# A change to a kernel

A Trainium2 kernel in Tile. Each change is traced through the code before it is run; then its result is given, and at the end why.

## The inputs

From the reference program:

~~~python
D_MODEL = 1024
BATCH = 1
SEQ = 512
DEPTH = 2
N_MIXERS = 2
N_S5_LAYERS = (DEPTH + 1) // 2
N_ATTN_LAYERS = DEPTH // 2
S5_GROUP = 16
S5_GROUPS = D_MODEL // S5_GROUP
S5_STATE = 64
S5_DT_MIN = 1e-3
S5_DT_MAX = 1e-1
S5_EIG_CLIP = -1e-4
ATTN_HEAD_DIM = 64
ATTN_HEADS = D_MODEL // (2 * ATTN_HEAD_DIM)
Q_BLOCK = 128
REL_BUCKETS = 32
REL_MAX_DIST = 128
D_FF = 2816
CONV_WIDTH = 3
NORM_EPS = 1e-6
SUBLN_EPS = 1e-5
kernel_name = "hybrid_s5_diffattn_convffn_encoder"
_drawn_inputs = setup_inputs
def setup_inputs(seed: int = 0) -> dict:
    key = jax.random.key(seed)
    ks = jax.random.split(key, 32)
    nA, nB = N_S5_LAYERS, N_ATTN_LAYERS
    G, P, C = S5_GROUPS, S5_STATE, S5_GROUP
    D, F, dh = D_MODEL, D_FF, ATTN_HEAD_DIM
    nrm = jax.random.normal
    f32 = jnp.float32
    lam_im_base = jnp.pi * jnp.arange(P, dtype=f32)
    return {
        "x": nrm(ks[0], (BATCH, SEQ, D), f32),
        "rel_bias": 0.5 * nrm(ks[1], (REL_BUCKETS, ATTN_HEADS), f32),
        "norm_mix_g": 1.0 + 0.02 * nrm(ks[2], (DEPTH, D), f32),
        "norm_ffn_g": 1.0 + 0.02 * nrm(ks[3], (DEPTH, D), f32),
        "final_norm_g": 1.0 + 0.02 * nrm(ks[4], (D,), f32),
        "s5_lambda_re": -0.5 + 0.01 * nrm(ks[5], (nA, 2, G, P), f32),
        "s5_lambda_im": lam_im_base + 0.01 * nrm(ks[6], (nA, 2, G, P), f32),
        "s5_log_step": jax.random.uniform(ks[7], (nA, 2, G), f32,
                                          minval=math.log(S5_DT_MIN), maxval=math.log(S5_DT_MAX)),
        "s5_b_re": nrm(ks[8], (nA, 2, G, P, C), f32) * (0.5 / C) ** 0.5,
        "s5_b_im": nrm(ks[9], (nA, 2, G, P, C), f32) * (0.5 / C) ** 0.5,
        "s5_c_re": nrm(ks[10], (nA, 2, G, C, P), f32) * (0.5 / P) ** 0.5,
        "s5_c_im": nrm(ks[11], (nA, 2, G, C, P), f32) * (0.5 / P) ** 0.5,
        "s5_d": nrm(ks[12], (nA, D), f32),
        "s5_glu_w": nrm(ks[13], (nA, D, D), f32) * D ** -0.5,
        "s5_glu_b": 0.01 * nrm(ks[14], (nA, D), f32),
        "attn_w_qkv": nrm(ks[15], (nB, D, 3 * D), f32) * D ** -0.5,
        "attn_lambda_q1": 0.1 * nrm(ks[16], (nB, dh), f32),
        "attn_lambda_k1": 0.1 * nrm(ks[17], (nB, dh), f32),
        "attn_lambda_q2": 0.1 * nrm(ks[18], (nB, dh), f32),
        "attn_lambda_k2": 0.1 * nrm(ks[19], (nB, dh), f32),
        "attn_subln_g": 1.0 + 0.02 * nrm(ks[20], (nB, 2 * dh), f32),
        "attn_w_o": nrm(ks[21], (nB, D, D), f32) * D ** -0.5,
        "ffn_w_up": nrm(ks[22], (DEPTH, D, 2 * F), f32) * D ** -0.5,
        "ffn_conv_w": nrm(ks[23], (DEPTH, CONV_WIDTH, 2 * F), f32) * CONV_WIDTH ** -0.5,
        "ffn_conv_b": 0.01 * nrm(ks[24], (DEPTH, 2 * F), f32),
        "ffn_w_down": nrm(ks[25], (DEPTH, F, D), f32) * F ** -0.5,
    }
def setup_inputs(seed=0):
    import zlib
    import numpy as np
    out = dict(_drawn_inputs(seed))
    spreads = {}
    factors = {'norm_ffn_g': 2.976,
     'final_norm_g': 24.284,
     's5_lambda_re': 200.0,
     's5_glu_b': 8.0,
     'attn_subln_g': 84.306,
     'ffn_conv_b': 4.931,
     's5_lambda_im': 24.32,
     's5_log_step': 25.515,
     's5_b_re': 33.728,
     's5_b_im': 33.56,
     's5_c_re': 33.704,
     's5_c_im': 33.4}
    for name, (base, spread) in spreads.items():
        noise = np.random.default_rng([zlib.crc32(name.encode()), seed]).standard_normal(out[name].shape)
        drawn = base * np.exp(spread * noise) if base else spread * noise
        out[name] = __import__('jax').numpy.asarray(drawn.astype(out[name].dtype))
    for name, factor in factors.items():
        out[name] = (out[name] * factor).astype(out[name].dtype)
    return out
~~~

## The kernel

This version passes the check below. Parts that the changes do not touch are left out, as marked.

~~~python
import math
from contextlib import ExitStack
import numpy as np
import concourse.bass as bass
import concourse.tile as tile
from concourse import mybir
from concourse._compat import with_exitstack
F32 = mybir.dt.float32
F32R = mybir.dt.float32r
I32 = mybir.dt.int32
AF = mybir.ActivationFunctionType
ALU = mybir.AluOpType
AX = mybir.AxisListType
PSUM = bass.MemoryType.PSUM
D = 1024
T = 512
NF = 22
LAMBDA_INIT = 0.8 - 0.6 * math.exp(-0.3 * 1)
EXP_C = [1.0 / math.factorial(k) for k in range(8)]
LOG2E = 1.4426950408889634
LN2_HI = 0.693359375
LN2_LO = -2.12194440e-4
MAGIC = 12582912.0
TWO_PI_1 = 6.28125
TWO_PI_2 = float(np.float32(np.round((2 * math.pi - 6.28125) * 2 ** 21) / 2 ** 21))
TWO_PI_3 = float(np.float32(2 * math.pi - 6.28125 - TWO_PI_2))
PI_CLAMP = 3.1415925
C_GLUB, C_MIX1, C_FFN0, C_FFN1, C_FIN, C_CW, C_CB, C_SUB = 0, 8, 16, 24, 32, 40, 304, 392
NVEC = 393
DBG = None
@with_exitstack
def trunk(ctx, tc, xs, xt, sp, bx, cx, sv, vec, lamv, biasw, wglu, wup, wdn, wv, wqk, wo, out):
    nc = tc.nc
    V, S, G, PE, SY = nc.vector, nc.scalar, nc.gpsimd, nc.tensor, nc.sync
    def pool(name, bufs, side=None, space=None):
        kw = dict(name=name, bufs=bufs, reuse_waits="tile")
        if side:
            kw["side"] = side
        if space:
            kw["space"] = space
        return tc.alloc_tile_pool(**kw)
    ctx.enter_context(tc.manual_schedule())
# ... lines 43 to 45 left out
    def arena(dt, shape, name):
        return ap_.tile(shape, dt, tag="A", name=name)
    u = hup.tile([128, 64, 64], F32, tag="hu", name="u")
    s5c = pool("s5c", 1, "left")
    spt = s5c.tile([128, 3, 64], F32, name="spt")
    cft = s5c.tile([128, 2, 2, 2, 32], F32, name="cft")
    prd = s5c.tile([128, 2, 2, 2, 32], F32, name="prd")
    sct = s5c.tile([128, 192], F32, name="sct")
    svt = s5c.tile([128, 64 + 16 + 16 + 128], F32, name="svt")
    ident = const.tile([128, 128], F32, name="ident")
    vect = const.tile([128, NVEC], F32, name="vect")
    izp = pool("iz", 1, "left")
    IZ = izp.tile([128, 64, 2, 2, 32], F32, name="IZ")
    syp = pool("syp", 4, "left")
    cpool = pool("cpool", 1, "right")
    cxt = cpool.tile([128, 2, 2048 + 16], F32, name="cxt")
    PR = cpool.tile([128, 8, 128], F32, name="PR")
    PI = cpool.tile([128, 8, 128], F32, name="PI")
    vs = pool("vs", 1, "right")
    bxt = arena(F32, [128, 2, 2048], "bxt")
    SY.dma_start(out=spt, in_=sp)
    SY.dma_start(out=svt, in_=sv[:, 0:224])
    for i in range(4):
        SY.dma_start(out=u[:, 16 * i:16 * i + 16], in_=xs[:, 1024 * i:1024 * i + 1024])
    SY.dma_start(out=ident, in_=sv[:, 224:352])
    SY.dma_start(out=bxt, in_=bx)
    SY.dma_start(out=cxt, in_=cx)
    SY.dma_start(out=vect, in_=vec)
    gnu = svt[:, 0:64]
    dq = svt[:, 64:80]
    dmask = svt[:, 80:96]
    bd = svt[:, 96:224]
    ones = const.tile([128, 1], F32, name="ones")
    V.memset(ones, 1.0)
    warm = s5c.tile([128, 1], F32, name="warm")
    S.activation(warm, ones, AF.Sin)
    units = [(wglu[i], 2048) for i in range(4)]
    def ffn_units(l):
        us = [(wup[l, j], 2048) for j in range(12)]
        us += [(wdn[l, m], 1408) for m in range(8)]
        us += [(wup[l, j], 2048) for j in range(12, 22)]
        us += [(wdn[l, 8 + m], 1408) for m in range(8)]
        return us
# ... lines 89 to 93 left out
    class WStream:
        def __init__(self):
            self.raw, self.hl, self.nd, self.ns, self.cur = {}, {}, 0, 0, -1
        def dma(self):
            i = self.nd
            if i < len(units):
                src, n = units[i]
                r = self.rawp.tile([128, 2048], F32, tag="raw", name=f"raw{i}")
                SY.dma_start(out=r[:, 0:n], in_=src)
                self.raw[i] = r
                self.nd += 1
        def split(self, half, parts="hl", eng=V):
            i = self.ns
            if i >= len(units):
                return
            n = units[i][1]
            if half == 0 and "h" in parts:
                self.hl[i] = (
                    self.whl.tile([128, 2048], F32R, tag="hi", name=f"hi{i}"),
                    self.whl.tile([128, 2048], F32R, tag="lo", name=f"lo{i}"),
                )
            h0, h1 = (0, n // 256 * 128) if half == 0 else (n // 256 * 128, n)
            hi, lo = self.hl[i]
            if "h" in parts:
                S.activation(hi[:, h0:h1], self.raw[i][:, h0:h1], AF.Copy)
            if "l" in parts:
                eng.tensor_tensor(lo[:, h0:h1], self.raw[i][:, h0:h1], hi[:, h0:h1].bitcast(F32), op=ALU.subtract)
                if half == 1:
                    del self.raw[i]
                    self.ns += 1
        def start(self):
            self.cur += 1
            while self.nd < min(self.cur + 3, len(units)):
                self.dma()
            return self.hl.pop(self.cur)
    ws = WStream()
    def rsqrt(dst, src, tmp, iters=3, V=V):
        V.tensor_scalar(dst.bitcast(I32), src.bitcast(I32), -0.5, 1597463007.0, op0=ALU.mult, op1=ALU.add)
        for _ in range(iters):
            V.tensor_tensor(tmp, dst, dst, op=ALU.mult)
            if V is G:
                V.tensor_tensor(tmp, tmp, src, op=ALU.mult)
                V.tensor_scalar(tmp, tmp, -0.5, 1.5, op0=ALU.mult, op1=ALU.add)
                V.tensor_tensor(dst, dst, tmp, op=ALU.mult)
                continue
            V.scalar_tensor_tensor(tmp, tmp, -0.5, src, op0=ALU.mult, op1=ALU.mult)
            V.scalar_tensor_tensor(dst, tmp, 1.5, dst, op0=ALU.add, op1=ALU.mult)
    def chains(*gens):
        live = list(gens)
        while live:
            for g in list(live):
                try:
                    next(g)
                except StopIteration:
                    live.remove(g)
# ... lines 149 to 153 left out
    def tmp(n=64):
        o = nxt[0]
        nxt[0] += n
        assert nxt[0] <= 4096
        return tsc[:, o:o + n]
    ssp = ps1.tile([128, 512], F32, tag="k", name="ssp", bufs=2)
    for i in range(4):
        S.activation(sq[:, 1024 * i:1024 * i + 1024], uf[:, 1024 * i:1024 * i + 1024], AF.Square)
    for i in range(8):
        PE.matmul(ssp, lhsT=bd, rhs=sq[:, 512 * i:512 * i + 512], start=(i == 0), stop=(i == 7))
    def gain(g0, g1):
        for gi in range(g0, g1):
            S.activation(u[:, gi], u[:, gi], AF.Copy, scale=gnu[:, gi:gi + 1])
    for c in range(3, 8):
        ug = u[:, 8 * c:8 * c + 8]
        G.tensor_tensor(ug, ug, gnu[:, 8 * c:8 * c + 8].unsqueeze(2).to_broadcast([128, 8, 64]), op=ALU.mult)
    lre, lim, lst = spt[:, 0], spt[:, 1], spt[:, 2]
    def vexp(dst, z):
# ... lines 172 to 174 left out
        V.tensor_scalar(n, z, LOG2E, MAGIC, op0=ALU.mult, op1=ALU.add)
        yield
        V.tensor_scalar(n, n, MAGIC, None, op0=ALU.subtract)
        yield
        V.scalar_tensor_tensor(r, n, -LN2_HI, z, op0=ALU.mult, op1=ALU.add)
        yield
        V.scalar_tensor_tensor(r, n, -LN2_LO, r, op0=ALU.mult, op1=ALU.add)
        yield
        V.tensor_scalar(p, r, EXP_C[7], None, op0=ALU.mult)
        yield
        for k in range(6, 0, -1):
            V.scalar_tensor_tensor(p, p, EXP_C[k], r, op0=ALU.add, op1=ALU.mult)
            yield
        V.tensor_scalar(r.bitcast(I32), n, 127.0, 8388608.0, op0=ALU.add, op1=ALU.mult)
        yield
        V.scalar_tensor_tensor(dst, p, 1.0, r, op0=ALU.add, op1=ALU.mult)
# ... lines 191 to 193 left out
    def ch_den():
        V.tensor_scalar(lre, lre, -1e-4, None, op0=ALU.min)
        yield
        V.tensor_tensor(q1, lre, lre, op=ALU.mult)
        yield
        V.tensor_tensor(q2, lim, lim, op=ALU.mult)
        yield
        V.tensor_tensor(den, q1, q2, op=ALU.add)
        yield
        V.reciprocal(den, den)
        yield
    def ch_ang():
        V.tensor_tensor(ang, step, lim, op=ALU.mult)
# ... lines 207 to 209 left out
        V.tensor_scalar(nn, nn, MAGIC, None, op0=ALU.subtract)
# ... lines 211 to 218 left out
        S.activation(sh, rr, AF.Sin, scale=0.5)
# ... lines 220 to 224 left out
        V.tensor_tensor(cs, sh, sh, op=ALU.mult)
# ... lines 226 to 228 left out
    def ch_mag():
        V.tensor_tensor(zz, step, lre, op=ALU.mult)
        yield
        yield from vexp(mag, zz)
# ... lines 233 to 235 left out
    PRh = s5c.tile([128, 9, 64], F32, name="PRh")
    PIh = s5c.tile([128, 9, 64], F32, name="PIh")
# ... lines 238 to 247 left out
        V.tensor_tensor(v[0], ar, br, op=ALU.mult)
        yield
        V.tensor_tensor(v[1], ai, bi, op=ALU.mult)
        yield
        V.tensor_tensor(v[2], ar, bi, op=ALU.mult)
        yield
        V.tensor_tensor(v[3], ai, br, op=ALU.mult)
        yield
        V.tensor_tensor(orr, v[0], v[1], op=ALU.subtract)
        yield
        V.tensor_tensor(oi, v[2], v[3], op=ALU.add)
        yield
    def pk(k, n=1):
        if n == 1:
            return PRh[:, k], PIh[:, k]
        return [x[:, k:k + 1].to_broadcast([128, n, 64]) for x in (PRh, PIh)]
# ... lines 264 to 268 left out
        V.tensor_tensor(q1, nr, lre, op=ALU.mult)
# ... lines 270 to 272 left out
        V.tensor_tensor(q2, nr, lim, op=ALU.mult)
        yield
        V.tensor_tensor(q1, q1, q3, op=ALU.add)
        yield
        V.tensor_tensor(q4, q4, q2, op=ALU.subtract)
# ... lines 278 to 283 left out
    def ch_p():
        yield from cmul(*pk(2), *pk(1), *pk(1), 1, alt=1)
        yield from cmul(*pk(4), *pk(2), *pk(2), 1, alt=1)
# ... lines 287 to 292 left out
    F = {}
    def ftab(g4):
        if g4 == 0:
            f = F[g4] = vs.tile([128, 2, 2, 8, 16], F32, name="F0")
        else:
            f = F[g4] = ps1.tile([128, 2, 2, 8, 16], F32, tag="F", name="F", bufs=2)
# ... lines 299 to 311 left out
    rst = s5c.tile([128, 64], F32, name="rst")
    def tok():
        ss, ms, rt = tmp(), tmp(), tmp()
        V.tensor_reduce(ss, ssp.rearrange("p (g j) -> p j g", j=64), axis=AX.X, op=ALU.add)
        G.tensor_scalar(ms, ss, 1.0 / D, 1e-6, op0=ALU.mult, op1=ALU.add)
        rsqrt(rst, ms, rt, V=G)
    def unorm(c):
        ub = u[:, 8 * c:8 * c + 8]
        G.tensor_tensor(ub, ub, rst.unsqueeze(1).to_broadcast([128, 8, 64]), op=ALU.mult)
    ddg = vs.tile([128, 16, 16], F32, name="ddg")
# ... lines 322 to 331 left out
    KF = syp.tile([128, 64, 16], F32, tag="yy", name="KF")
    KB = syp.tile([128, 64, 16], F32, tag="yy", name="KB")
    Xb, Yb = (bxt[:, i].rearrange("p (d c) -> p d c", c=16) for i in range(2))
    X1, X2 = (cxt[:, i, 0:2048].rearrange("p (d c) -> p d c", c=16) for i in range(2))
    def bc(x, d0):
        return x[:, d0:d0 + 8].unsqueeze(2).to_broadcast([128, 8, 8, 16])
    def kbc(tab):
        return tab.rearrange("p k d -> p d k").unsqueeze(3).to_broadcast([128, 8, 8, 16])
    W = []
    def wbuild():
        for b4 in range(4):
            wt = arena(F32, [128, 2, 16, 8, 16], f"W{b4}")
            W.append(wt)
            for hf in range(2):
                for dr in range(2):
                    d0 = dr * 64 + (2 * b4 + hf) * 8
                    dst = wt[:, dr, hf * 8:hf * 8 + 8]
                    w2 = cpool.tile([128, 8, 8, 16], F32, tag="w2", name="w2", bufs=1)
# ... lines 350 to 375 left out
    def in_mm(b, vts):
        p2, dr = divmod(b, 2)
        if b < 15:
            ips = ps1.tile([128, 4, 2, 64], F32, tag="ips", name="ips", bufs=1)
        else:
            ips = ps1.tile([128, 8, 2, 64], F32, tag="vb2", name="ips", bufs=1)[:, 0:4]
# ... lines 382 to 393 left out
    def kt(p2, kq):
        ktp = ps1.tile([128, 2, 2, 128], F32, tag="k", name="ktp", bufs=2)
        for dr in range(2):
            for q in range(2):
                PE.transpose(ktp[:, dr, q], kq[:, dr, q], ident)
        for dr, kk in ((0, KF), (1, KB)):
            S.copy(
                kk[:, p2 * 8:p2 * 8 + 8].rearrange("p (q i) c -> p q i c", q=2),
                ktp[:, dr].rearrange("p q (i c) -> p q i c", c=32)[:, :, :, 0:16],
            )
    vtt, kqs = {}, {}
    kps = None
    def vmul(b):
        p2, dr = divmod(b, 2)
        f = F[p2 // 2]
        fl = (p2 % 2) * 8
        vb = vs.tile([128, 8, 8, 16], F32, tag="vb", name="vb", bufs=4)
        V.tensor_tensor(vb, bc(Xb, dr * 64 + p2 * 8), kbc(f[:, dr, 0, :, fl:fl + 8]), op=ALU.mult)
        return vb, f[:, dr, 1, :, fl:fl + 8]
    vnext = vmul(0)
    for b in range(19):
        p2, dr = divmod(b, 2)
        if b < 16:
            d0 = dr * 64 + p2 * 8
            vb, f2 = vnext
            vb2 = ps1.tile([128, 8, 8, 16], F32, tag="vb2", name="vb2", bufs=1)
# ... lines 420 to 424 left out
        for q in range(2):
            if b < 16:
                last = b == 15 and q == 1
                vtp = ps1.tile([128, 4, 128], F32, tag="F" if last else "vtp", name="vtp", bufs=2 if last else 1)
                for i in range(4):
                    PE.transpose(vtp[:, i], vb[:, q * 4 + i].rearrange("p k c -> p (k c)"), ident)
                vt = vs.tile([128, 4, 128], F32, tag="vt", name="vt", bufs=4)
# ... lines 432 to 438 left out
        if b < 16:
            if dr == 0:
                kps = ps1.tile([128, 2, 2, 128], F32, tag="k", name="kps", bufs=2)
# ... lines 442 to 452 left out
            if dr == 1:
                kq = vs.tile([128, 2, 2, 128], F32, tag="kq", name="kq", bufs=2)
# ... lines 455 to 476 left out
    TT = tp.tile([128, 8, 64, 16], F32, name="TT")
    for t in range(8):
        SY.dma_start(out=TT[0:16 * (t + 1), t], in_=KF[16 * (7 - t):128])
# ... lines 480 to 483 left out
    acc = [s5c.tile([128, 2, 32], F32, name=f"acc{i}") for i in range(2)]
    def intra(bk):
        yp = ps2.tile([128, 4, 8, 16], F32, tag="yp", name="yp", bufs=8)
        yb[bk] = yp
        for pl in range(4):
            for e in range(2):
                gi = (bk * 4 + pl) * 2 + e
                PE.matmul(yp[64 * e:64 * e + 64, pl], lhsT=u[:, gi], rhs=TT[:, :, gi], start=(pl == 0), stop=False,
                          skip_group_check=True)
    NB, NH = 8, 6
    ys = [s5c.tile([128, 4, 8, 16], F32, name=f"ys{i}") for i in range(8 - NB)]
# ... lines 495 to 500 left out
    St = syp.tile([128, 8, 2, 2, 32], F32, tag="yy", name="St")
    V.memset(St[:, 0], 0.0)
    def out_half(bk, half, dr):
        yp = yb[bk]
        j0 = 32 * half
        for pl in range(4):
            pr = bk * 4 + pl
            for e in range(2):
                gl = (pr % 8) * 2 + e
                r0 = 64 * e + j0
                PE.matmul(yp[r0:r0 + 32, pl], lhsT=IZ[:, j0:j0 + 32, dr, e, pr], rhs=W[pr // 8][:, dr, gl],
                          start=False, stop=True, skip_group_check=True, tile_position=(0, r0))
    S.activation(warm, ones, AF.Gelu_apprx_tanh)
    def states(St, b8, dr):
        for e in range(2):
            for ri in range(2):
                src = St[64 * e:64 * e + 64, :, dr, ri]
                if dr == 0:
                    dst = IZ[64 * ri:64 * ri + 64, b8:b8 + 8, dr, e]
                else:
                    dst = IZ[64 * ri:64 * ri + 64, 56 - b8:64 - b8, dr, e]
                    src = src[:, ::-1]
                (V.tensor_copy if b8 == 56 and dr == 1 else S.copy)(dst, src)
    for s in range(64):
        sl = s % 8
        cur = St[:, sl]
        if s < 63:
            if sl == 7:
                Sn = syp.tile([128, 8, 2, 2, 32], F32, tag="yy", name="St")
# ... lines 530 to 558 left out
    ws.rawp = pool("raw", 2, "right")
    ws.whl = pool("whl", 2, "right")
    ws.dma()
    ws.dma()
    gx = [None, None]
    def ghl(m):
        i = (m % 4) * 2 + m // 4
        t = gx[i // 4]
        return t[:, i % 4, 0], t[:, i % 4, 1]
    Yt = {}
    def out_fin(bk):
        if bk >= NB:
            yb[bk] = ps2.tile([128, 4, 8, 16], F32, tag="yp", name="yp", bufs=8)
            for pl in range(4):
                pr = bk * 4 + pl
                for dr in range(2):
                    for e in range(2):
                        PE.matmul(yb[bk][64 * e:64 * e + 64, pl], lhsT=IZ[:, :, dr, e, pr],
                                  rhs=W[pr // 8][:, dr, (pr % 8) * 2 + e], start=(pl + dr == 0), stop=True,
                                  skip_group_check=True)
        else:
            if bk == 0:
                out_half(0, 1, 0)
# ... lines 582 to 585 left out
        if bk % 2 == 0:
            Yt[bk // 2] = syp.tile([128, 8, 8, 16], F32, tag="yy", name="Y")
        Y = Yt[bk // 2]
        dst = Y[:, :, (bk % 2) * 4:(bk % 2) * 4 + 4]
        src = yb.pop(bk).rearrange("p r t c -> p t r c")
        if bk >= NB:
            V.tensor_tensor(dst, src, ys[bk - NB].rearrange("p r t c -> p t r c"), op=ALU.add)
        else:
            V.tensor_copy(dst, src)
    def gelu(blk):
        Y = Yt.pop(blk)
        if blk % 2 == 0:
            gx[blk // 2] = arena(F32R, [128, 4, 2, 512], f"gx{blk}")
        for e in range(2):
            tr = ps2.tile([128, 64, 8], F32, tag="yp", name="tr", bufs=8)
            for t in range(8):
                PE.transpose(tr[:, :, t], Y[64 * e:64 * e + 64, t].rearrange("p r c -> p (r c)"),
                             ident[64 * e:64 * e + 64, 64 * e:64 * e + 64])
            gt = gtp.tile([128, 512], F32, tag="gt", name="gt")
            S.activation(gt, tr.rearrange("p j t -> p (j t)"), AF.Gelu_apprx_tanh)
            ghi, glo = ghl(e * 4 + blk)
            S.activation(ghi, gt, AF.Copy)
            V.tensor_tensor(glo, gt, ghi.bitcast(F32), op=ALU.subtract)
    gtp = pool("gt", 2, "left")
    ws.split(0, eng=G)
    ws.split(1, eng=G)
    for bk in range(8):
        out_fin(bk)
# ... lines 614 to 620 left out
    h = hup.tile([128, 8, 512], F32, tag="hu", name="h")
    for i in range(2):
        SY.dma_start(out=h[:, 4 * i:4 * i + 4], in_=xt[:, 2048 * i:2048 * i + 2048].rearrange("p (m t) -> p m t", t=512))
    ps2.release()
    syp.release()
# ... lines 626 to 629 left out
    xhi = xnp.tile([128, 8, 512], F32R, name="xhi")
    xlo = xnp.tile([128, 8, 512], F32R, name="xlo")
    psd = [None]
    def mm3(ps, wh, wl, xh, xl, first, last):
        PE.matmul(ps, lhsT=wh, rhs=xh, start=first, stop=False)
        PE.matmul(ps, lhsT=wh, rhs=xl, start=False, stop=False)
        PE.matmul(ps, lhsT=wl, rhs=xh, start=False, stop=last)
    ssum = [None]
    pend = []
    def settle():
        for f in pend:
            f()
        pend.clear()
    def norm_part(m, gcol, first, split=True):
        settle()
        if split:
            gc = vect[:, gcol + m:gcol + m + 1]
            S.activation(xhi[:, m], h[:, m], AF.Copy, scale=gc)
            pend.append(lambda: V.scalar_tensor_tensor(
                xlo[:, m], h[:, m], gc, xhi[:, m].bitcast(F32), op0=ALU.mult, op1=ALU.subtract))
        sqt = wk.tile([128, 512], F32, tag="sqt", name="sqt", bufs=2)
        S.activation(sqt, h[:, m], AF.Square)
        if first:
            ssum[0] = wk.tile([128, 512], F32, tag="ssum", name="ssum", bufs=1)
            G.tensor_copy(ssum[0], sqt)
        else:
            G.tensor_tensor(ssum[0], ssum[0], sqt, op=ALU.add)
    def rstd_stat(src, n, eps, V=V):
        st = psd[0].tile([128, 512], F32, tag="aux", name="st", bufs=1)
        for q in range(4):
            PE.matmul(st[:, q:q + 1], lhsT=src[:, 128 * q:128 * q + 128], rhs=ones, start=True, stop=True)
        t3 = wk.tile([128, 3, 4], F32, tag="t3", name="t3", bufs=2)
        if V is G:
            S.activation(t3[:, 0], st[:, 0:4], AF.Copy, bias=eps, scale=1.0 / n)
        else:
            V.tensor_scalar(t3[:, 0], st[:, 0:4], 1.0 / n, eps, op0=ALU.mult, op1=ALU.add)
        rsqrt(t3[:, 1], t3[:, 0], t3[:, 2], V=V)
        return t3[:, 1]
    def rstd_bcast(rt, n):
        rp = psd[0].tile([128, 512], F32, tag="aux", name="rp", bufs=1)
        for q in range(4):
            PE.matmul(rp[:, 128 * q:128 * q + 128], lhsT=rt[:, q:q + 1].to_broadcast([128, 128]), rhs=ident,
                      start=True, stop=True)
        rb = wk.tile([128, 512], F32, tag="rb" if n == D else "ssum", name="rb", bufs=1)
        S.copy(rb, rp)
        return rb
    psd[0] = pool("ps3", 1, space=PSUM)
    gl = pool("glu", 1, "left")
    lamt = gl.tile([128, 4, 64], F32, name="lamt")
    S.dma_start(out=lamt, in_=lamv)
    lt = gl.tile([128, 2, 64], F32, name="lt")
    lsum = gl.tile([128, 4], F32, name="lsum")
# ... lines 682 to 685 left out
    nlam = const.tile([128, 1], F32, name="nlam")
    V.tensor_tensor(nlam, lsum[:, 3:4], lsum[:, 2:3], op=ALU.subtract)
    V.tensor_scalar(nlam, nlam, -LAMBDA_INIT, None, op0=ALU.add)
    gsub = const.tile([128, 1], F32, name="gsub")
    V.tensor_scalar(gsub, vect[:, C_SUB:C_SUB + 1], 1.0 - LAMBDA_INIT, None, op0=ALU.mult)
    hb = gl.tile([128, 8], F32, name="hb")
    V.tensor_scalar(hb, vect[:, C_GLUB:C_GLUB + 8], 0.5, None, op0=ALU.mult)
    korder = [0, 4, 1, 5, 2, 6, 3, 7]
    gsum = []
    def gate_sum(m):
        gsum.append(gl.tile([128, 512], F32, tag="gs", name="gs", bufs=2))
        G.tensor_tensor(gsum[-1], *(x.bitcast(F32) for x in ghl(m)), op=ALU.add)
    gate_sum(0)
    for un in range(4):
        wh, wl = ws.start()
        for ml in range(2):
            m = 2 * un + ml
            ws.split(ml, "h")
            gs = gsum.pop()
            if m < 7:
                gate_sum(m + 1)
            ps = psd[0].tile([128, 512], F32, tag="mm", name="ps", bufs=6)
            for ki, k in enumerate(korder):
                ghi, glo = ghl(k)
                o = (ml * 8 + k) * 128
                mm3(ps, wh[:, o:o + 128], wl[:, o:o + 128], ghi, glo, ki == 0, ki == 7)
            th = gl.tile([128, 512], F32, tag="th", name="th", bufs=2)
            S.activation(th, ps, AF.Tanh, bias=hb[:, m:m + 1], scale=0.5)
            ws.split(ml, "l")
            V.scalar_tensor_tensor(th, th, 1.0, gs, op0=ALU.add, op1=ALU.mult)
            V.scalar_tensor_tensor(h[:, m], th, 0.5, h[:, m], op0=ALU.mult, op1=ALU.add)
            norm_part(m, C_FFN0, m == 0)
    if DBG:
        SY.dma_start(out=DBG["h1"], in_=h.rearrange("p m t -> p (m t)"))
    gl.release()
    settle()
    def ffn(l, next_gcol):
        fp = pool(f"ffn{l}", 1, "left")
        tpb = [fp.tile([128, 514], F32, name=f"tpb{i}") for i in range(4)]
        for t in tpb:
            G.memset(t[:, 0:514:513], 0.0)
        _, rb = None, None
        acts = {}
        state = {"rb": None, "slot": None, "nt": 0}
        later = []
        def evac(j, gv, ps):
            tb = tpb[state["nt"] % 4]
            state["nt"] += 1
            c = gv * NF + j
            cw = [vect[:, C_CW + (l * 3 + i) * 44 + c:C_CW + (l * 3 + i) * 44 + c + 1] for i in range(3)]
            cb = vect[:, C_CB + l * 44 + c:C_CB + l * 44 + c + 1]
            V.tensor_tensor(tb[:, 1:513], ps, state["rb"], op=ALU.mult)
            acc = fp.tile([128, 512], F32, tag="acc", name="acc", bufs=4)
            S.activation(acc, tb[:, 1:513], AF.Identity, bias=cb, scale=cw[1])
            flush()
            later.append(lambda: conv(j, gv, tb, cw, acc))
        def conv(j, gv, tb, cw, acc):
            V.scalar_tensor_tensor(acc, tb[:, 0:512], cw[0], acc, op0=ALU.mult, op1=ALU.add)
            V.scalar_tensor_tensor(acc, tb[:, 2:514], cw[2], acc, op0=ALU.mult, op1=ALU.add)
            if gv == 0:
                S.activation(acc, acc, AF.Silu)
                state["gate"] = acc
                return
            a0 = state["gate"]
            if j % 4 == 0:
                state["slot"] = arena(F32R, [128, 4, 2, 512], f"act{l}_{j}")
            hi, lo = (state["slot"][:, j % 4, i] for i in range(2))
            V.tensor_tensor(a0, a0, acc, op=ALU.mult)
            S.activation(hi, a0, AF.Copy)
            later.append(lambda: V.tensor_tensor(lo, a0, hi.bitcast(F32), op=ALU.subtract))
            acts[j] = (hi, lo)
        def flush():
            todo = later[:]
            later.clear()
            for f in todo:
                f()
        def upmm(w, gv, k, ps):
            o = (gv * 8 + k) * 128
            mm3(ps, w[0][:, o:o + 128], w[1][:, o:o + 128], xhi[:, k], xlo[:, k], k == 0, k == 7)
        def up(j):
            w = ws.start()
            if j == 0:
                ws.split(0)
                pss = [psd[0].tile([128, 512], F32, tag="mm", name="ps", bufs=6) for _ in range(2)]
                for k in range(8):
                    for gv in range(2):
                        upmm(w, gv, k, pss[gv])
                ws.split(1)
                state["first"] = pss, rstd_stat(ssum[0], D, 1e-6)
                return
            for gv in range(2):
                ws.split(gv, "h")
                ps = psd[0].tile([128, 512], F32, tag="mm", name="ps", bufs=6)
                for k in range(8):
                    upmm(w, gv, k, ps)
                    if j == 1 and gv == 0 and k == 5:
                        ws.split(0, "l")
                        pss, rt = state["first"]
                        state["rb"] = rstd_bcast(rt, D)
                        evac(0, 0, pss[0])
                        evac(0, 1, pss[1])
                evac(j, gv, ps)
                if j > 1 or gv == 1:
                    ws.split(gv, "l")
        def down(hf):
            flush()
            for m in range(8 if hf == 0 or l == 0 else 6):
                wh, wl = ws.start()
                if m == 0:
                    flush()
                ws.split(0)
                ws.split(1)
                ps = psd[0].tile([128, 512], F32, tag="mm", name="ps", bufs=6)
                for k in range(11):
                    ah, al = acts[hf * 11 + k]
                    mm3(ps, wh[:, k * 128:k * 128 + 128], wl[:, k * 128:k * 128 + 128], ah, al, k == 0, k == 10)
                V.tensor_tensor(h[:, m], ps, h[:, m], op=ALU.add)
                if hf == 1 and l == 0:
                    norm_part(m, next_gcol, m == 0)
                elif hf == 1:
                    norm_part(m, next_gcol, m == 0, False)
                    S.activation(hg[:, m], h[:, m], AF.Copy, scale=vect[:, next_gcol + m:next_gcol + m + 1])
        def finish():
            w = {}
            st = psd[0].tile([128, 512], F32, tag="aux", name="st", bufs=1)
            sq = {}
            gc = [vect[:, next_gcol + m:next_gcol + m + 1] for m in range(8)]
            def stat(c, src, first, last):
                for q in range(2 * c, 2 * c + 2):
                    PE.matmul(st[:, q:q + 1], lhsT=src(q), rhs=ones, start=first and q == 0, stop=last,
                              skip_group_check=True)
            def newton(c):
                stat(c, lambda q: sq[c][:, 128 * (q % 2):128 * (q % 2) + 128], False, True)
                t3 = sq["t", c] = wk.tile([128, 3, 4], F32, tag="t3", name="t3", bufs=2)[:, :, 0:2]
                V.tensor_scalar(t3[:, 0], st[:, 2 * c:2 * c + 2], 1.0 / D, 1e-6, op0=ALU.mult, op1=ALU.add)
                rsqrt(t3[:, 1], t3[:, 0], t3[:, 2])
            def scale(c):
                cs = slice(256 * c, 256 * c + 256)
                rp = psd[0].tile([128, 512], F32, tag="mm", name="rp", bufs=6)[:, 0:256]
                for q in range(2):
                    PE.matmul(rp[:, 128 * q:128 * q + 128], lhsT=sq["t", c][:, 1, q:q + 1].to_broadcast([128, 128]),
                              rhs=ident, start=True, stop=True)
                if c == 0:
                    rb = wk.tile([128, 512], F32, tag="rb", name="rb", bufs=1)[:, 0:256]
                    S.copy(rb, rp)
                for m in (0, 1, 5, 2, 3, 6, 4, 7) if c == 0 else range(8):
                    if m == 7:
                        V.scalar_tensor_tensor(hg[:, m, cs], h[:, m, cs], gc[m], rp, op0=ALU.mult, op1=ALU.mult)
                    elif c == 0 and m in (5, 6):
                        G.tensor_tensor(hg[:, m, cs], hg[:, m, cs], rb, op=ALU.mult)
                    else:
                        V.tensor_tensor(hg[:, m, cs], hg[:, m, cs], rp, op=ALU.mult)
                for i, (a, b) in enumerate(((0, 2), (2, 4), (4, 6), (6, 7), (7, 8)) if c else ((0, 2), (2, 4), (4, 6), (6, 8))):
                    (S if c and i % 2 else SY).dma_start(out=outv[:, a:b, cs], in_=hg[:, a:b, cs])
            for c in range(2):
                cs = slice(256 * c, 256 * c + 256)
                for m in (6, 7):
                    if c == 0:
                        w[m] = ws.start()
                        if m == 6:
                            ws.split(0)
                            ws.split(1)
                            settle()
                    wh, wl = w[m]
                    ps = psd[0].tile([128, 512], F32, tag="mm", name="ps", bufs=6)[:, 0:256]
                    for k in range(11):
                        ah, al = acts[11 + k]
                        mm3(ps, wh[:, k * 128:k * 128 + 128], wl[:, k * 128:k * 128 + 128], ah[:, cs], al[:, cs],
                            k == 0, k == 10)
                        if m == 7 and k == 8:
                            stat(c, lambda q: ssum[0][:, 128 * q:128 * q + 128], True, False)
                        if c == 1 and m == 6 and k == 4:
                            newton(0)
                        if c == 1 and m == 7 and k == 4:
                            scale(0)
                    V.tensor_tensor(h[:, m, cs], ps, h[:, m, cs], op=ALU.add)
                    sq[c] = wk.tile([128, 512], F32, tag="sqt", name="sqt", bufs=2)[:, 0:256]
                    S.activation(sq[c], h[:, m, cs], AF.Square)
                    if m == 6:
                        G.tensor_tensor(ssum[0][:, cs], ssum[0][:, cs], sq[c], op=ALU.add)
                        S.activation(hg[:, m, cs], h[:, m, cs], AF.Copy, scale=gc[m])
            newton(1)
            scale(1)
        for j in range(12):
            up(j)
        down(0)
        for j in range(12, 22):
            up(j)
        down(1)
        if l == 1:
            finish()
        settle()
        fp.release()
    ffn(0, C_MIX1)
    psd[0].release()
    if DBG:
        SY.dma_start(out=DBG["h2"], in_=h.rearrange("p m t -> p (m t)"))
    at = pool("attn", 1, "left")
    psd[0] = pool("ps4", 1, space=PSUM)
    def bank(tag, name):
        return psd[0].tile([128, 512], F32, tag=tag, name=name, bufs={"sc": 3, "tr": 1, "pj": 2, "pv": 1, "aux": 1}[tag])
    vsl = [arena(F32R, [128, 4, 2, 512], f"v{i}") for i in range(2)]
    for eh in range(2):
        vps = [bank(t, "vps") for t in (("sc", "sc", "sc", "tr"), ("pj", "pj", "pv", "sc"))[eh]]
        for un in range(4):
            wh, wl = ws.start()
            ws.split(0)
            ws.split(1)
            for kl in range(2):
                k = un * 2 + kl
                for q in range(4):
                    xh, xl = xhi[:, k, 128 * q:128 * q + 128], xlo[:, k, 128 * q:128 * q + 128]
                    wk_h, wk_l = wh[:, kl * 512:kl * 512 + 512], wl[:, kl * 512:kl * 512 + 512]
                    PE.matmul(vps[q], lhsT=xh, rhs=wk_h, start=(k == 0), stop=False)
                    PE.matmul(vps[q], lhsT=xh, rhs=wk_l, start=False, stop=False)
                    PE.matmul(vps[q], lhsT=xl, rhs=wk_h, start=False, stop=(k == 7))
            if eh == 0 and un == 1:
                rtok = rstd_stat(ssum[0], D, 1e-6)
                rtk = const.tile([128, 4], F32, name="rtk")
                V.tensor_copy(rtk, rtok)
            if eh == 0 and un == 2:
                rbt = rstd_bcast(rtk, D)
        for q in range(4):
            hi, lo = vsl[eh][:, q, 0], vsl[eh][:, q, 1]
            S.activation(hi, vps[q], AF.Copy, scale=rtk[:, q:q + 1])
            V.scalar_tensor_tensor(lo, vps[q], rtk[:, q:q + 1], hi.bitcast(F32), op0=ALU.mult, op1=ALU.subtract)
    qk = {}
    post = []
    hold = []
    def flush():
        for f in post:
            f()
        post[:] = hold
        hold.clear()
    def proj(hd, which):
        st = {}
        def evac(ps):
            if which == 0:
                qk[hd] = at.tile([128, 5, 512], F32R, tag="qk", name="qkt", bufs=2)
            tq = wk.tile([128, 512], F32, tag="sqt", name="tq", bufs=2)
            V.scalar_tensor_tensor(tq, ps, 0.125 if which == 0 else 1.0, rbt, op0=ALU.mult, op1=ALU.mult)
            t = qk[hd]
            rows = (slice(0, 64), slice(64, 128))
            for c in range(2):
                S.activation(t[rows[c], 2 * which + c], tq[rows[c]], AF.Copy)
            for c in range(2):
                V.tensor_tensor(t[rows[1 - c], c] if which == 0 else t[rows[c], 4], tq[rows[c]],
                                t[rows[c], 2 * which + c].bitcast(F32), op=ALU.subtract)
            if which == 1:
                for c in range(2):
                    S.activation(t[rows[1 - c], 2 + c], tq[rows[c]], AF.Copy)
        def part(k0):
            def f():
                if k0 == 0:
                    st["w"] = ws.start()
                    st["ps"] = bank("pj", "pj")
                if k0 % 4 == 0:
                    ws.split(k0 // 4, eng=G)
                wh, wl = st["w"]
                for k in range(k0, k0 + 2):
                    mm3(st["ps"], wh[:, k * 128:k * 128 + 128], wl[:, k * 128:k * 128 + 128], xhi[:, k], xlo[:, k],
                        k == 0, k == 7)
                if k0 == 6:
                    (hold if which == 0 and hd > 1 else post).append(lambda: evac(st["ps"]))
            return f
        return [part(k0) for k0 in (0, 2, 4, 6)]
    ot = {}
    wop = {}
    def owt(hf, m):
        un = 2 * hf + m // 4
        if un not in wop:
            wop[un] = ws.start()
        return wop[un]
    def osum(hf, m, ps, ks):
        wh, wl = owt(hf, m)
        for k in ks:
            o = ((m % 4) * 4 + k) * 128
            mm3(ps, wh[:, o:o + 128], wl[:, o:o + 128], ot[hf][:, k, 0], ot[hf][:, k, 1], k == 0, k == 3)
    def oadd(hf, m, ps, first=False):
        V.tensor_tensor(h[:, m], ps, h[:, m], op=ALU.add)
        if hf == 1:
            norm_part(m, C_FFN1, first)
    def ofull(hf, m):
        def f():
            ps = bank("pj", "po")
            osum(hf, m, ps, range(4))
            oadd(hf, m, ps)
            if m % 2 == 0:
                ws.split(m % 4 // 2)
        return f
    sc, mxs, pds, biases = {}, {}, {}, {}
    def load_bias(hd):
        biases[hd] = at.tile([128, 896], F32, tag="bias", name="bias", bufs=2)
        SY.dma_start(out=biases[hd], in_=biasw[hd])
    def scores(i):
        hd, q = divmod(i, 4)
        t = qk[hd]
        mx = mxs[i] = at.tile([128, 8], F32, tag="mx", name="mx", bufs=4)
        pss = [bank("sc", "sc") for _ in range(2)]
        for c in range(2):
            PE.matmul(pss[c], lhsT=t[:, c, 128 * q:128 * q + 128], rhs=t[:, 2 + c], start=True, stop=False)
        for c in range(2):
            r = slice(64 * c, 64 * c + 64)
            PE.matmul(pss[c], lhsT=t[r, c, 128 * q:128 * q + 128], rhs=t[r, 4], start=False, stop=True)
        sc[i] = []
        for c in range(2):
            s = at.tile([128, 512], F32, tag=f"s{c}", name="s", bufs=3 - c)
            V.tensor_tensor_reduce(s, pss[c], biases[hd][:, 384 - 128 * q:896 - 128 * q], op0=ALU.add, op1=ALU.max,
                                   scale=1.0, scalar=-3.0e38, accum_out=mx[:, c:c + 1])
            sc[i].append(s)
        V.tensor_scalar(mx[:, 2:4], mx[:, 0:2], -1.0, None, op0=ALU.mult)
    def expo(i):
        mx = mxs[i]
        for c in range(2):
            S.activation(sc[i][c], sc[i][c], AF.Exp, bias=mx[:, 2 + c:3 + c], accum_out=mx[:, 4 + c:5 + c])
    def norm1(i):
        mx = mxs[i]
        V.reciprocal(mx[:, 6:8], mx[:, 4:6])
        V.tensor_tensor(mx[:, 7:8], mx[:, 7:8], nlam, op=ALU.mult)
        S.activation(sc[i][1], sc[i][1], AF.Copy, scale=mx[:, 7:8])
    def norm2(i):
        s0, s1 = sc.pop(i)
        V.scalar_tensor_tensor(s0, s0, mxs.pop(i)[:, 6:7], s1, op0=ALU.mult, op1=ALU.add)
        pds[i] = s0
    ptt = arena(F32R, [128, 4, 2, 512], "pt")
    def transp(i):
        pd = pds.pop(i)
        q = i % 4
        ps = bank("tr", "ptp").rearrange("p (k t) -> p k t", t=128)
        for kt in range(4):
            PE.transpose(ps[:, kt], pd[:, 128 * kt:128 * kt + 128], ident)
        hi, lo = ptt[:, :, 0, 128 * q:128 * q + 128], ptt[:, :, 1, 128 * q:128 * q + 128]
        S.activation(hi, ps, AF.Copy)
        return lambda: V.tensor_tensor(lo, ps, hi.bitcast(F32), op=ALU.subtract)
    pvs = {}
    def pv(hd):
        ps = bank("pv", "pvp")
        for kt in range(4):
            c0 = 128 * (hd % 4)
            vh, vl = (vsl[hd // 4][:, kt, i, c0:c0 + 128] for i in range(2))
            mm3(ps, vh, vl, ptt[:, kt, 0], ptt[:, kt, 1], kt == 0, kt == 3)
        sqt = wk.tile([128, 512], F32, tag="sqt", name="sqt", bufs=2)
        S.activation(sqt, ps, AF.Square)
        pvs[hd] = (ps, sqt)
    def sub1(hd, eng=G):
        pvs[hd] += (rstd_stat(pvs[hd][1], 128, 1e-5, eng),)
    def sub2(hd):
        ps, _, rt = pvs.pop(hd)
        rb = rstd_bcast(rt, 128)
        pvs[hd] = (ps, rb)
    def sub3(hd):
        ps, rb = pvs.pop(hd)
        tq = wk.tile([128, 512], F32, tag="sqt", name="tq", bufs=2)
        V.scalar_tensor_tensor(tq, ps, gsub, rb, op0=ALU.mult, op1=ALU.mult)
        if hd % 4 == 0:
            ot[hd // 4] = arena(F32R, [128, 4, 2, 512], f"o{hd}")
        o = ot[hd // 4]
        S.activation(o[:, hd % 4, 0], tq, AF.Copy)
        post.insert(0, lambda: V.tensor_tensor(o[:, hd % 4, 1], tq, o[:, hd % 4, 0].bitcast(F32), op=ALU.subtract))
    load_bias(0)
    load_bias(1)
    for f in proj(0, 0) + proj(0, 1):
        f()
        flush()
    flush()
    fill = []
    for hd in range(1, 8):
        fill += proj(hd, 0) + proj(hd, 1)
    fill += [ofull(0, m) for m in range(8)]
    fill = fill[::-1]
    def fl(n=1):
        for _ in range(n):
            if fill:
                fill.pop()()
    fl(4)
    for i in range(32):
        hd, q = divmod(i, 4)
        if q == 0 and 0 < hd < 7:
            load_bias(hd + 1)
        if i >= 9 and q == 1:
            sub3((i - 9) // 4)
        if i >= 1:
            norm1(i - 1)
        scores(i)
        late = i >= 6 and i % 4 == 2
        lo = transp(i - 2) if i >= 2 and not late else None
        if late:
            pv((i - 6) // 4)
        expo(i)
        if lo:
            lo()
        if i >= 1:
            norm2(i - 1)
        if late:
            transp(i - 2)()
        flush()
        if i < 26:
            fl()
        if i >= 8 and q == 0:
            sub2((i - 8) // 4)
        fl()
        if late:
            sub1((i - 6) // 4)
    sub2(6)
    norm1(31)
    pp = {}
    def part(m, tag):
        pp[m] = bank(tag, "po")
        osum(1, m, pp[m], range(3))
    fl()
    lo = transp(30)
    lo()
    norm2(31)
    sub3(6)
    flush()
    fl()
    part(0, "sc")
    transp(31)()
    ws.split(0)
    ws.split(1)
    part(1, "sc")
    pv(7)
    part(2, "sc")
    sub1(7, V)
    part(3, "tr")
    sub2(7)
    part(4, "pj")
    sub3(7)
    flush()
    for n, m in enumerate(range(8)):
        if m not in pp:
            part(m, ("pj", "pv", "sc")[m - 5])
        osum(1, m, pp[m], [3])
        oadd(1, m, pp[m], n == 0)
        if m == 3:
            ws.split(0, "h")
            ws.split(1, "h")
            ws.split(0, "l")
        elif m == 4:
            ws.split(1, "l")
    settle()
    if DBG:
        SY.dma_start(out=DBG["h3"], in_=h.rearrange("p m t -> p (m t)"))
    at.release()
    psd[0].release()
    psd[0] = pool("ps5", 1, space=PSUM)
    fin = pool("fin", 1, "left")
    hg = fin.tile([128, 8, 512], F32, name="hg")
    outv = out.rearrange("p (m t) -> p m t", t=512)
    ffn(1, C_FIN)
    if DBG:
        SY.dma_start(out=DBG["h4"], in_=h.rearrange("p m t -> p (m t)"))
    psd[0].release()
    fin.release()
    wk.release()
    xnp.release()
    ws.whl.release()
    ws.rawp.release()
    ap_.release()
    hup.release()
    const.release()
def _buckets():
    rel = np.arange(-511, 512)
    n = np.abs(rel)
    nf = np.maximum(n, 1).astype(np.float32)
    large = 8 + (np.log(nf / np.float32(8)) / np.float32(math.log(128 / 8)) * np.float32(8)).astype(np.int32)
    large = np.minimum(large, 15)
    return np.where(rel > 0, 16, 0) + np.where(n < 8, n, large)
def _layout(i):
# ... lines 1155 to 1160 left out
    def dgp(v):
        return v.reshape(2, 2, 32, 64).transpose(0, 3, 2, 1).reshape(128, 64)
    ls = np.broadcast_to(a["s5_log_step"][0][:, :, None], (2, 64, 64))
    r["sp"] = f(np.stack([dgp(a["s5_lambda_re"][0]), dgp(a["s5_lambda_im"][0]), dgp(ls)], 1))
    def bl(v):
        return v.reshape(2, 2, 32, 64, 16).transpose(3, 0, 2, 1, 4).reshape(64, 2048)
    def cl(v):
        return v.reshape(2, 2, 32, 16, 64).transpose(4, 0, 2, 1, 3).reshape(64, 2048)
# ... lines 1169 to 1177 left out
    sv[:, 0:64] = np.tile(gn, (8, 1))
# ... lines 1179 to 1181 left out
    sv[:, 64:80] = dqv.reshape(128, 16)
    sv[:, 80:96] = (np.arange(128)[:, None] % 32 == np.arange(16)[None])
    sv[:, 96:224] = (np.arange(128)[:, None] // 16 == np.arange(128)[None] // 16)
    sv[:, 224:352] = np.eye(128, dtype=np.float32)
    r["sv"] = sv
    vec = np.zeros((128, NVEC), np.float32)
    def cols(v):
        return v.reshape(-1, 128).T
# ... lines 1190 to 1198 left out
    lam = np.stack([a["attn_lambda_q1"][0], a["attn_lambda_k1"][0], a["attn_lambda_q2"][0], a["attn_lambda_k2"][0]])
    r["lamv"] = f(np.broadcast_to(lam[None], (128, 4, 64)))
    tbl = a["rel_bias"][_buckets()]
    idx = np.clip(np.arange(896)[None] - 384 - np.arange(128)[:, None] + 511, 0, 1022)
    r["biasw"] = f(tbl[idx].transpose(2, 0, 1))
    w = a["s5_glu_w"][0].reshape(8, 128, 4, 2, 128)
# ... lines 1205 to 1217 left out
_ORDER = ["xs", "xt", "sp", "bx", "cx", "sv", "vec", "lamv", "biasw", "wglu", "wup", "wdn", "wv", "wqk", "wo"]
def kernel(**inputs):
    import concourse.bacc as _bacc
    from concourse.bass_utils import run_bass_kernel_spmd as _run
    arrays = _layout(inputs)
    nc = _bacc.Bacc("TRN2", target_bir_lowering=False, num_devices=1)
    args = [nc.dram_tensor(n, arrays[n].shape, F32, kind="ExternalInput").ap() for n in _ORDER]
    o = nc.dram_tensor("out", (128, 4096), F32, kind="ExternalOutput").ap()
    with tile.TileContext(nc) as tc:
        trunk(tc, *args, o)
    r = _run(nc, [arrays], core_ids=[0])
    y = np.asarray(r.results[0]["out"])
    return np.ascontiguousarray(y.reshape(128, 8, 512).transpose(2, 1, 0).reshape(1, T, D))
~~~

## The check

Each version is built for the chip and then run in the instruction-level simulator with its race detector on. The run must end, and the outputs must be finite and agree with the reference within bounds. A version can fail by a data race, a semaphore race, a deadlock, NaN or inf, wrong values, a read of memory that it has not written, or a refusal by the build. The simulator fills memory that was never written with NaN and refuses most reads of bytes that still belong to an earlier tile. Tile gives a tile its slot at its first write; tiles of one tag take their slots in the order in which the code first writes them, while other ready work may be reordered; a deadlock over slots is found when the kernel is built.

## Change 1, to the kernel above

~~~diff
--- before.py
+++ after.py
@@ -27,7 +27,6 @@
 PI_CLAMP = 3.1415925
 C_GLUB, C_MIX1, C_FFN0, C_FFN1, C_FIN, C_CW, C_CB, C_SUB = 0, 8, 16, 24, 32, 40, 304, 392
 NVEC = 393
-DBG = None
 @with_exitstack
 def trunk(ctx, tc, xs, xt, sp, bx, cx, sv, vec, lamv, biasw, wglu, wup, wdn, wv, wqk, wo, out):
     nc = tc.nc
@@ -715,8 +714,6 @@
             V.scalar_tensor_tensor(th, th, 1.0, gs, op0=ALU.add, op1=ALU.mult)
             V.scalar_tensor_tensor(h[:, m], th, 0.5, h[:, m], op0=ALU.mult, op1=ALU.add)
             norm_part(m, C_FFN0, m == 0)
-    if DBG:
-        SY.dma_start(out=DBG["h1"], in_=h.rearrange("p m t -> p (m t)"))
     gl.release()
     settle()
     def ffn(l, next_gcol):
@@ -767,9 +764,16 @@
             if j == 0:
                 ws.split(0)
                 pss = [psd[0].tile([128, 512], F32, tag="mm", name="ps", bufs=6) for _ in range(2)]
-                for k in range(8):
+                for k in range(10):
                     for gv in range(2):
-                        upmm(w, gv, k, pss[gv])
+                        o = (gv * 8 + k) * 128
+                        if k < 8:
+                            PE.matmul(pss[gv], lhsT=w[0][:, o:o + 128], rhs=xhi[:, k], start=k == 0, stop=False)
+                            PE.matmul(pss[gv], lhsT=w[0][:, o:o + 128], rhs=xlo[:, k], start=False, stop=False)
+                    for gv in range(2):
+                        o = (gv * 8 + k - 2) * 128
+                        if k > 1:
+                            PE.matmul(pss[gv], lhsT=w[1][:, o:o + 128], rhs=xhi[:, k - 2], start=False, stop=k == 9)
                 ws.split(1)
                 state["first"] = pss, rstd_stat(ssum[0], D, 1e-6)
                 return
@@ -878,8 +882,6 @@
         fp.release()
     ffn(0, C_MIX1)
     psd[0].release()
-    if DBG:
-        SY.dma_start(out=DBG["h2"], in_=h.rearrange("p m t -> p (m t)"))
     at = pool("attn", 1, "left")
     psd[0] = pool("ps4", 1, space=PSUM)
     def bank(tag, name):
@@ -912,6 +914,11 @@
     qk = {}
     post = []
     hold = []
+    lows = []
+    def lower():
+        for f in lows:
+            f()
+        lows.clear()
     def flush():
         for f in post:
             f()
@@ -928,12 +935,14 @@
             rows = (slice(0, 64), slice(64, 128))
             for c in range(2):
                 S.activation(t[rows[c], 2 * which + c], tq[rows[c]], AF.Copy)
-            for c in range(2):
-                V.tensor_tensor(t[rows[1 - c], c] if which == 0 else t[rows[c], 4], tq[rows[c]],
-                                t[rows[c], 2 * which + c].bitcast(F32), op=ALU.subtract)
+            def low():
+                for c in range(2):
+                    V.tensor_tensor(t[rows[1 - c], c] if which == 0 else t[rows[c], 4], tq[rows[c]],
+                                    t[rows[c], 2 * which + c].bitcast(F32), op=ALU.subtract)
+            lows.append(low)
             if which == 1:
                 for c in range(2):
-                    S.activation(t[rows[1 - c], 2 + c], tq[rows[c]], AF.Copy)
+                    G.dma_start(out=t[rows[1 - c], 2 + c], in_=t[rows[c], 2 + c])
         def part(k0):
             def f():
                 if k0 == 0:
@@ -946,7 +955,7 @@
                     mm3(st["ps"], wh[:, k * 128:k * 128 + 128], wl[:, k * 128:k * 128 + 128], xhi[:, k], xlo[:, k],
                         k == 0, k == 7)
                 if k0 == 6:
-                    (hold if which == 0 and hd > 1 else post).append(lambda: evac(st["ps"]))
+                    post.append(lambda: evac(st["ps"]))
             return f
         return [part(k0) for k0 in (0, 2, 4, 6)]
     ot = {}
@@ -971,7 +980,7 @@
             osum(hf, m, ps, range(4))
             oadd(hf, m, ps)
             if m % 2 == 0:
-                ws.split(m % 4 // 2)
+                ws.split(m % 4 // 2, eng=G)
         return f
     sc, mxs, pds, biases = {}, {}, {}, {}
     def load_bias(hd):
@@ -1048,6 +1057,7 @@
         f()
         flush()
     flush()
+    lower()
     fill = []
     for hd in range(1, 8):
         fill += proj(hd, 0) + proj(hd, 1)
@@ -1057,7 +1067,7 @@
         for _ in range(n):
             if fill:
                 fill.pop()()
-    fl(4)
+    fl(6)
     for i in range(32):
         hd, q = divmod(i, 4)
         if q == 0 and 0 < hd < 7:
@@ -1067,6 +1077,7 @@
         if i >= 1:
             norm1(i - 1)
         scores(i)
+        lower()
         late = i >= 6 and i % 4 == 2
         lo = transp(i - 2) if i >= 2 and not late else None
         if late:
@@ -1079,7 +1090,7 @@
         if late:
             transp(i - 2)()
         flush()
-        if i < 26:
+        if i < 25:
             fl()
         if i >= 8 and q == 0:
             sub2((i - 8) // 4)
@@ -1089,27 +1100,31 @@
     sub2(6)
     norm1(31)
     pp = {}
-    def part(m, tag):
-        pp[m] = bank(tag, "po")
-        osum(1, m, pp[m], range(3))
+    def part(m, tag, ks=range(3)):
+        if m not in pp:
+            pp[m] = bank(tag, "po")
+        osum(1, m, pp[m], ks)
+    norm2(31)
     fl()
-    lo = transp(30)
-    lo()
-    norm2(31)
+    transp(30)()
+    fl()
     sub3(6)
     flush()
-    fl()
-    part(0, "sc")
+    part(0, "sc", (0, 1))
+    part(1, "sc", (0, 1))
     transp(31)()
     ws.split(0)
     ws.split(1)
-    part(1, "sc")
+    part(0, "sc", (2,))
+    part(1, "sc", (2,))
     pv(7)
     part(2, "sc")
     sub1(7, V)
     part(3, "tr")
+    part(4, "pj", (0,))
     sub2(7)
-    part(4, "pj")
+    part(4, "pj", (1, 2))
+    part(5, "pj")
     sub3(7)
     flush()
     for n, m in enumerate(range(8)):
@@ -1124,8 +1139,6 @@
         elif m == 4:
             ws.split(1, "l")
     settle()
-    if DBG:
-        SY.dma_start(out=DBG["h3"], in_=h.rearrange("p m t -> p (m t)"))
     at.release()
     psd[0].release()
     psd[0] = pool("ps5", 1, space=PSUM)
@@ -1133,8 +1146,6 @@
     hg = fin.tile([128, 8, 512], F32, name="hg")
     outv = out.rearrange("p (m t) -> p m t", t=512)
     ffn(1, C_FIN)
-    if DBG:
-        SY.dma_start(out=DBG["h4"], in_=h.rearrange("p m t -> p (m t)"))
     psd[0].release()
     fin.release()
     wk.release()
~~~

### Trace

1. Inventory, in diff order.
- `DBG` and its four dump blocks are removed.
- `up(0)`: the `wl` matmuls trail by two in a ten-trip loop over two "mm" banks.
- `lows`/`lower()` are new. `evac` defers its V subtracts, and for `which == 1` two S copies become `G.dma_start` (F32R to F32R, 64 partitions by 512).
- `hold` is no longer fed.
- `ofull` splits with `eng=G`.
- `fl(4)` becomes `fl(6)`, and `i < 26` becomes `i < 25`.
- Epilogue: `part` takes `ks`, `norm2(31)` moves ahead of `transp(30)`, parts 0, 1 and 4 are cut in pieces, and part 5 goes early on "pj".

2. `DBG`: all four printed uses go with the definition. The names h1 to h4 were debug outputs only.

3. `up(0)` trips.
- k=0: per gv, `wh*xhi` with start=True, then `wh*xlo`; no trailing matmul.
- k=2: `o=(gv*8+0)*128` with `xhi[:,0]`.
- k=8, 9: only the trailing part, with indices 6 and 7; stop at k==9. The first `o`, (gv*8+9)*128, is computed but never sliced.
- Each bank gets 8+8+8 products, as before. Does the second group's start clear the first group's bits? `pss[0]` and `pss[1]` are separate one-bank tiles, and the PSUM page of the Trainium skill confines a `first_mm` clear to its own bank. The sums stand.

4. Fill schedule.
- `fill` holds 56 proj parts and 8 `ofull`. Six go before the loop, then indices 6+2i and 7+2i for i=0..24, reaching index 55.
- i=25..31 take 56..62. The first epilogue `fl()` takes 63, `ofull(0,7)`; the second finds an empty list, which is guarded.
- `ofull(0,0)` runs at i=25. `sub3(3)` ran at i=21 and its low part in that iteration's flush, so `ot[0]` is complete.

5. Do evacuations and lows arrive before `scores` reads them?
- `proj(hd,0)` ends at index 8(hd-1)+3. For hd=1 this is in `fl(6)`, evac at i=0, low at i=1.
- For hd=2 it is popped at i=2, evac in flush at i=3, low after `scores(4)`. For hd=7: popped at 22, evac at 23, low at 24.
- `proj(hd,1)`: hd=2 popped at i=4, evac 5, low 6, needed at 8. hd=7: popped 24, evac 25, low 26, needed at 28.
- Head 0: an explicit `lower()` follows the prologue flush. All are in time.

6. "qk" has two slots. `qk[2]` takes the slot of `qk[0]` in the flush at i=3, and `scores(3)`, the last reader, is issued earlier in that trip. `qk[7]` at 23 replaces `qk[5]`, last read by `scores(23)`. Dropping `hold` is therefore compatible with `fl(6)`; the S write waits on matmuls already queued ahead.

7. Could the deferred low hold `tq` (tag "sqt", bufs=2) past a new tile, leaving V waiting on itself?
- Prologue: `tq(0,0)` and `tq(0,1)` occupy two slots, then both lows run. No third tile comes between.
- i=0: `tq(1,0)`; i=1: low after scores, then `tq(1,1)`; i=2: low.
- Steady state: i=9: `sub3` writes tq in slot A, its low runs first in flush by `post.insert(0,...)`, then evac takes B. i=10: `lower()` reads B, then `pv` takes A, read by `sub1` in the same trip. i=11: evac takes B. i=12: low. i=13: `sub3` takes A, whose `sub1` reader is queued.
- No request ever meets a slot whose reader is still unissued. The cycle does not form.

8. Closures: `low` binds `t` and `tq` of its own `evac` call, and `hd`/`which` are arguments of `proj`. No late binding error.

9. The DMA.
- For c=0: out `t[64:128, 2]`, in `t[0:64, 2]`, written by the preceding S copy of `tq[rows[c]]`. The old code put the same rounded value in the other half, so a copy gives equal numbers.
- Legality: the DMA page of the Trainium skill says a float32r destination always casts and casts need SWDGE; this is issued from G, which is SWDGE. Partition is in dim 0, rows are contiguous, both ends are SBUF.
- Ordering: the RAW on S and the later PE read of `t[:, 2+c]` are tile accesses tracked with semaphores. Old-slot readers were awaited by the S write on which the DMA depends.
- The source and destination halves are disjoint. `low` reads only `t[rows[c], 2+c]` and writes `t[rows[c], 4]`, so it does not touch the DMA's destination.
- G's queue: the DMA waits on S, which waits on V and proj matmuls; those need weight lows issued on G earlier. No loop.

10. V operands in `low` are unchanged: `tq[rows[c]]` and `t[rows[c],...]` start in the same quadrant.

11. "pj", bufs=2: with `fl(6)`, `proj(1,0)` and the open `proj(1,1)` fill both. evac(1,0) is at i=0, evac(1,1) at i=1 before index 8 asks for a bank. Later trips also flush before the next start.

12. `ofull` with G: raw, hi and lo are all SBUF, so the PSUM ban for GpSimd is not touched. Split order is kept: m=0,2 split wo1, m=4,6 split wo2, before `owt(1,0)` starts it. The wo3 split takes wo1's slot after `ofull(0,7)`, its last reader.

13. Epilogue.
- `norm1(31)` precedes `norm2(31)`, and `expo(31)` is done. `transp(30)` and `transp(31)` fill columns 2 and 3 before `pv(7)`.
- `part(0)` runs ks 0,1 then 2 then [3]; start only at k=0, stop at k=3. Head 6 (k=2) is ready after `sub3(6)` and flush.
- Part 4 allocates "pj" once, guarded by `m not in pp`; part 5 takes the other "pj", free after `oadd(0,7)`. wo3 is split before `part(4,...)`.
- Final loop: m=6 gets "pv" after `sub3(7)`, m=7 gets "sc" after `oadd` of m=0. Tuple indices 1 and 2 are right.
- Starting wo3 issues a raw DMA into wo3's own raw slot, already split.

14. Weighing. `tables` and others are partly unseen, but no printed change reaches into them. The riskiest new access is the F32R `G.dma_start` across halves of `t`; it closes on its G issue and on the tracked write `S.activation(t[rows[c], 2 * which + c], ...)`. The `tq` deferral closes on `lower()` right after `scores(i)`. The forecast is a pass.

Verdict before the run: it passes the check (chance of passing: 88 in 100).

### Result

The version passed the check.

## Why change 1 passed

A near version deadlocked:

~~~text
DeadlockException: Deadlock detected!
Tile pj_5775 (needed by I-5780, InstMatmult from kernel.py::634) is waiting for a slot of tag 'pj' (without tag= or offset=, a tile's tag is its name) of pool 'ps4' (bufs=2); all of that tag's slots are held by pj_5590, pj_5708.
Tile raw61_5936 (needed by I-5937, InstDMACopy from kernel.py::102) is waiting for a slot of tag 'raw' of pool 'raw' (bufs=2); all of that tag's slots are held by raw59_5706, raw60_5773.
If the tiles on a line above must be live at the same time, raise bufs= for their tag or give some of them another tag.
  line 1225, in kernel: with tile.TileContext(nc) as tc:
~~~

From that version to this one (the hunks that bear on the fault; 12 others are left out):

~~~diff
--- before.py
+++ after.py
@@ -947,5 +956,5 @@
                         k == 0, k == 7)
                 if k0 == 6:
-                    (hold if which == 0 and hd > 1 else post).append(lambda: evac(st["ps"]))
+                    post.append(lambda: evac(st["ps"]))
             return f
         return [part(k0) for k0 in (0, 2, 4, 6)]
@@ -1058,5 +1068,5 @@
             if fill:
                 fill.pop()()
-    fl(4)
+    fl(6)
     for i in range(32):
         hd, q = divmod(i, 4)
@@ -1080,5 +1091,6 @@
             transp(i - 2)()
         flush()
-        fl((3, 2, 0, 3)[q] - 1 if i < 26 else 0)
+        if i < 25:
+            fl()
         if i >= 8 and q == 0:
             sub2((i - 8) // 4)
~~~

A tight place is tag "pj", bufs=2. A third projection asks for a bank in `st["ps"] = bank("pj", "pj")`, so the first one's `evac` must not lie behind the waiting matmul: in this loop, where the next flush comes only after `scores`, it must already stand in the code. Here each trip up to i=24 issues two fill parts, both after `flush()`. `proj(3,0)` ends with part 19 at i=6 and `post.append(lambda: evac(st["ps"]))` evacuates it at i=7. `proj(4,0)` asks at part 24, at i=9.

The near version issued 3, 2, 1, 3 parts per trip (`(3, 2, 0, 3)[q] - 1` plus the later `fl()`) after `fl(4)`, and sent `which == 0` for `hd > 1` through `hold`, one flush later. Part 19 fell at i=7, its evacuation at i=9, but part 24 came at i=8. `proj(3,0)` and `proj(3,1)` then held both banks: likely pj_5590 and pj_5708, with pj_5775 the third. The evacuation lay behind the waiting matmul. raw61 waits as well: raw59 and raw60 are held, likely because their splits come later in the stalled code. Which projection each id belongs to is counted, not printed.

The rule, first writes of a tag in code order with two slots, comes from the checker's statement and the message. The kernel before the change also had `hold`, but with two parts per trip part 24 came at i=10, after the evacuation at i=9.

The trace in hindsight. Step 11 decided it: index 8 asks for a bank only after `evac(1,1)` at i=1, and "Later trips also flush before the next start" covers the rest. Step 6 judged the removal of `hold` by "qk" slots only; the near run shows its weight lies in "pj" too.

Recounted: 56 projection parts and 8 `ofull`; part 55 at i=24; parts 56 to 62 at i=25 to 31; `qk[7]` at i=23; the "sqt" requests of step 7.

The result settles the slot doubts of "qk", "sqt" and "pj", and the build's acceptance of the F32R `G.dma_start`. Its behaviour on a chip was not run. Steps 12 and 13 assume the unit order, whose lines are left out.

To carry over. When a change alters how many deferred work parts run per trip, or which flush runs their evacuation, list for a two-slot tag the trip of each third request and the trip of the first tile's last reader. Under `tc.manual_schedule()`, with the second slot held too, the reader must not stand behind work that waits for that request; placed first in the code, it does not.
